# A change to a kernel

A Trainium2 kernel in raw Bass. Each change is traced through the code before it is run; then its result is given, and at the end why.

## The inputs

From the reference program:

~~~python
D_MODEL = 2048
BATCH = 1
SEQ = 256
DEPTH = 2
HEAD_DIM = 128
ATTN_WIDTH = D_MODEL // 2
N_Q_HEADS = ATTN_WIDTH // HEAD_DIM
N_KV_HEADS = max(1, N_Q_HEADS // 4)
GQA_GROUP = N_Q_HEADS // N_KV_HEADS
KV_WIDTH = N_KV_HEADS * HEAD_DIM
WINDOW = 128
BLOCK = 128
GMLP_WIDTH = D_MODEL - ATTN_WIDTH
GMLP_HEAD_DIM = 128
N_GMLP_HEADS = GMLP_WIDTH // GMLP_HEAD_DIM
CHUNK = 128
IN_WIDTH = ATTN_WIDTH + 2 * KV_WIDTH + 2 * GMLP_WIDTH
D_FF = 5632
CONV_WIDTH = 3
ROPE_THETA = 10000.0
EPS = 1e-6
MASK_VALUE = -1e30
DEPTH_2 = 1
ATTN_HEAD_DIM = 64
D_ATTN = D_MODEL // 2
N_ATTN_HEADS = D_ATTN // ATTN_HEAD_DIM
ROT_DIM = ATTN_HEAD_DIM // 4
ROPE_THETA_2 = 500000.0
DILATED_PATTERNS = ((128, 1), (512, 4), (2048, 16))
ATTN_BLOCK = 128
SSM_HEAD_DIM = 64
D_SSM = D_MODEL // 2
N_SSM_HEADS = D_SSM // SSM_HEAD_DIM
SSM_GROUPS = 4
SSM_STATE = 128
CONV_WIDTH_2 = 4
SSD_CHUNK = 128
D_CONV = D_SSM + 2 * SSM_GROUPS * SSM_STATE
DT_MIN = 1e-3
DT_MAX = 1e-1
D_MIX = D_ATTN + D_SSM
def setup_inputs(seed=0):
    out = dict(first_inputs(seed))
    for name, value in second_inputs(seed + 1).items():
        if name != "x":
            out[name + "_2"] = value
    return out
def setup_inputs(seed=0):
    import zlib
    import numpy as np
    out = dict(_drawn_inputs(seed))
    spreads = {}
    factors = {'q_norm_g': 7.435,
     'k_norm_g': 7.569,
     'sink': 8.0,
     'sgu_ln_g': 8.0,
     'sgu_ln_b': 8.0,
     'b_s': 6.525,
     'attn_out_g': 4.281,
     'sgu_out_g': 4.956,
     'norm2_g': 4.859,
     'conv_b': 8.0,
     'g_mix_2': 3.328,
     'g_q_2': 8.0,
     'g_k_2': 8.0,
     'g_attn_out_2': 6.392,
     'conv_b_2': 4.388,
     'd_skip_2': 18.049,
     'g_ssm_out_2': 6.296,
     'g_cross_2': 8.0,
     'g_mem_2': 8.0,
     'g_cq_2': 8.0,
     'g_ck_2': 8.0,
     'g_mlp_2': 12.584}
    for name, (base, spread) in spreads.items():
        noise = np.random.default_rng([zlib.crc32(name.encode()), seed]).standard_normal(out[name].shape)
        drawn = base * np.exp(spread * noise) if base else spread * noise
        out[name] = jnp.asarray(drawn.astype(out[name].dtype))
    for name, factor in factors.items():
        out[name] = (out[name] * factor).astype(out[name].dtype)
    return out
~~~

## The kernel

This version passes the check below. Parts that the changes do not touch are left out, as marked.

~~~python
import math
from contextlib import ExitStack, contextmanager
import numpy as np
import concourse.bass as bass
from concourse import mybir
F32 = mybir.dt.float32
F32R = mybir.dt.float32r
I32 = mybir.dt.int32
ALU = mybir.AluOpType
ACT = mybir.ActivationFunctionType
AX_X = mybir.AxisListType.X
P = 128
T = 256
TB = T // P
D = 2048
KC = D // P
LAYERS = 2
# ... lines 18 to 29 left out
SSM_HEADS, SSM_GROUPS = 16, 4
# ... lines 31 to 33 left out
CROSS_HEADS = 4
UP1, DOWN = 8, 4
UP2 = 4
LAYER_PIECES = IN1 + KC + BLOCKS1 * (UP1 + DOWN)
P_IN, P_OUT, P_FF = 0, IN1, IN1 + KC
P_IN2 = LAYERS * LAYER_PIECES
P_OUT2 = P_IN2 + IN2
P_KV = P_OUT2 + KC
P_CQ = P_KV + CROSS_HEADS
P_CV = P_CQ + CROSS_HEADS
P_CO = P_CV + CROSS_HEADS
# ... lines 45 to 60 left out
SQUARED, SUMMED = 4, 3
PREPS = 3 * KC
W_IN2 = 0
W_KV = W_IN2 + IN2
W_CQ = W_KV + CROSS_HEADS
W_CV = W_CQ + CROSS_HEADS
W_END = W_CV + CROSS_HEADS
LAYER_SUMS = 8 + 4 * BLOCKS1
S_OUT2 = LAYERS * LAYER_SUMS + 1
# ... lines 70 to 72 left out
UPS2 = LAYERS * (BLOCKS1 - 1)
UPC2 = 2 * LAYERS * BLOCKS1
def build(nc, x, xT, weights, wdt, params1, params2, consts, consts1, conv_rows, ln_rows, gain_rows, w_s, b_s, mem, positions, out):
    ctx = ExitStack()
    with ctx:
        sem = lambda name: ctx.enter_context(nc.semaphore(name))
        place = {"at": nc.sbuf_base + (-nc.sbuf_base) % 32}
        def at(name, shape, dt, offset):
            return nc.alloc_sbuf_tensor_at(name, [P, *shape], dt, offset=offset)
        def fixed(name, shape, dt=F32):
            t = at(name, shape, dt, place["at"])
            place["at"] += -(-4 * int(np.prod(shape)) // 32) * 32
            return t
        w_hi = fixed("w_hi", [W_SLOTS, PIECE], F32R)
        w_lo = fixed("w_lo", [W_SLOTS, PIECE], F32R)
# ... lines 88 to 95 stand in the diff
        AR = place["at"]
        assert place["at"] == AR
        arena = fixed("arena", [IN2, T])
        SQ = place["at"]
        sqa = fixed("square_sums", [2, T])
        sqt = fixed("squares", [2, T])
        bst = fixed("b_s_sb", [P])
        soft = fixed("softmax_small", [2, 6, 8])
        factors = fixed("factors", [2, T])
        nrm, rstd = factors[:, 0], factors[:, 1]
        ms = fixed("mean_square", [T])
        root = fixed("root", [T])
        tmp = fixed("newton", [T])
        cst = fixed("consts_sb", [NK])
        cs2 = fixed("cos_sin_2", [2, T])
        prm2 = fixed("params2_sb", [NP2 + 1])
        tk = fixed("token_factors", [4, 8])
        sst = fixed("x_square_sums", [TB, 4])
# ... lines 114 to 121 stand in the diff
        assert 4 * (LAYERS * NP1 + KC) <= KB
        gr = at("gate_tokens", [TB, 512], F32, AA)
        ur = at("up_tokens", [TB, 512], F32, AA + 4 * KB)
        prev = [at(n, [TB, 512], F32, AA + (8 + 4 * i) * KB) for i, n in enumerate(("gate_prev", "up_prev"))]
# ... lines 126 to 131 left out
        sq_x = at("sq_x", [KC, T], F32, AR + 16 * KB)
# ... lines 133 to 138 left out
        fixed("side", [10, T])
        rows = [at(n, [4, 512], F32, o) for n, o in (("gate_rows", AA + 24 * KB), ("up_rows", SK))]
        pt1 = at("pt1", [TB, 4, T], F32, SK)
        kvt = at("key_value_tokens", [TB, 512], F32, AR + 42 * KB)
        qt = [at(f"query_tokens{g}", [TB, 512], F32, AR + (G1 + 4 * g) * KB) for g in range(2)]
        qr = [at(f"roped_queries{g}", [TB, 512], F32, AR + (U1 + 4 * g) * KB) for g in range(2)]
        head_sq = at("head_squares", [20, P], F32, HA)
        tables = [at("query_tables", [2, TB, P], F32, AR + 46 * KB)]
        gain_sb = at("gain_rows_sb", [4, P], F32, AR + V1 * KB)
        gv = at("gate_values", [TB, 1024], F32, AR + G1 * KB)
        gu = at("gate_units", [TB, 1024], F32, AR + U1 * KB)
        ln_gain = at("ln_gain_rows", [1024], F32, AR + K1 * KB)
        ln_bias = at("ln_bias_rows", [1024], F32, AR + 28 * KB)
        gsm = fixed("gate_sums", [4, TB])
# ... lines 153 to 156 left out
        qf2 = fixed("query_factors", [4, HEADS2 * TB])
# ... lines 158 to 162 left out
        dtf = fixed("dt_biased", [T])
        arow = fixed("a_rows", [T])
        dtt = fixed("dt_tokens", [2, TB, SSM_HEADS])
        nat = fixed("neg_a_tokens", [TB, SSM_HEADS])
# ... lines 167 to 171 left out
        vt2 = at("vt2", [TB, 8 * P], F32, AR + V2 * KB)
        dec = at("decay", [2, 4, 3 * P], F32, AR + K2 * KB)
        cbm = at("cbm", [SSM_GROUPS, 3 * P], F32, AR + (XBC2 + 8) * KB)
        dtr = at("dt_rows", [4, T], F32, HA)
        rot_g2 = at("rot_gains_2", [2, P], F32, AR + Z2 * KB)
        cos_g2 = at("cos_gains_2", [2, T], F32, AR + (Z2 + 1) * KB)
        sq_y = at("sq_y", [8, T], F32, AR + K2 * KB)
        mem_sb = at("mem_sb", [KC, T], F32, AR + 32 * KB)
        pr3 = at("proj3", [12, T], F32, AR + 32 * KB)
        vt3 = at("vt3", [TB, 4 * P], F32, AR + 44 * KB)
# ... lines 182 to 187 left out
        ps = ctx.enter_context(nc.psum_tensor("ps", [P, 8, 512], F32))
# ... lines 189 to 204 left out
        prm_in = sem("prm_in")
        sgu_w_in = sem("sgu_w_in")
        mem_in = sem("mem_in")
        hi_done = sem("hi_done")
# ... lines 209 to 214 stand in the diff
        x_squared = sem("x_squared")
        x_tokens_in, wdt_in, wdt_hi_done, wdt_ready = (sem(n) for n in ("x_tokens_in", "wdt_in", "wdt_hi_done", "wdt_ready"))
        first_squares, gains_in, ones_in, second_half_in = (
            sem(n) for n in ("first_squares", "gains_in", "ones_in", "second_half_in"))
# ... lines 219 to 229 left out
        x_summed = sem("x_summed")
# ... lines 231 to 287 left out
        def _(sp):
# ... lines 289 to 299 left out
            with sp.Fori(1, PIECES // W_SLOTS) as i:
                for s in range(W_SLOTS):
                    piece = weights[sp.snap(W_SLOTS * i + s)]
                    sp.wait_ge(acc_done, W_SLOTS * i + (s + 1 - W_SLOTS))
# ... lines 304 to 311 left out
        def _(pool):
# ... lines 313 to 320 left out
            def add_squares(squared, summed, i, src, norm=None):
# ... lines 322 to 329 left out
                G.tensor_tensor(sqa[:], sqa[:], sqt[:], ALU.add).then_inc(x_summed, 1)
                pool.wait_ge(x_summed, summed + i)
            pool.wait_ge(acc_done, 4)
            pool.dma_start(xs[:], x.rearrange("(b p) d -> p b d", p=P)).then_inc(x_tokens_in, 16)
            for l in range(LAYERS):
                P0, N0, SQ0, SU0 = l * LAYER_PIECES, l * NORMS + 1, l * SQUARED, l * SUMMED + 1
                pool.wait_ge(acc_done, P0)
# ... lines 337 to 339 left out
                pool.wait_ge(acc_done, P0 + 4)
# ... lines 341 to 346 left out
                for i in range(4):
                    pool.wait_ge(heads_copied, 2 * l + i // 2 + 1)
                    add_squares(SQ0, SU0, i, proj[:, Q1 + 2 * i:Q1 + 2 * i + 2])
# ... lines 350 to 361 left out
                pool.wait_ge(acc_done, l * LAYER_PIECES + P_FF)
# ... lines 363 to 376 left out
            N0, SQ0, SU0 = LAYERS * NORMS + 1, LAYERS * SQUARED, LAYERS * SUMMED + 1
# ... lines 378 to 383 left out
            for part, (c0, dst) in enumerate(((K2, sq_k2), (Q2, sq_q2))):
                G.tensor_tensor(dst[:], proj[:, c0:c0 + 8], over(cos_g2[:, 1 - part], 8), ALU.mult).then_inc(qk_cos, 1)
            for n in range(4):
                pool.wait_ge(heads_copied, LAYERS * 2 + n + 1)
                add_squares(SQ0, SU0, n, proj[:, Q2 + 2 * n:Q2 + 2 * n + 2], N0 - 1)
            pool.wait_ge(act_ready, KC + LAYERS * PREPS + KC)
# ... lines 390 to 395 left out
            for i in range(8):
                add_squares(SQ0 + 4, SU0 + 3, i, mem_sb[:, 2 * i:2 * i + 2], N0 + 2)
        @block.tensor
# ... lines 399 to 415 stand in the diff
                for s in range(3):
                    if sums is not None and s == 0:
# ... lines 418 to 427 stand in the diff
            def tokens(p, s, acts, c0, bank, first=True, last=True):
                pe.wait_ge(w_ready, p + 1)
                for b in range(TB):
                    o = ps[:, bank + b, :]
                    for c in range(4):
                        a_hi, a_lo = (a[:, c0 + c, b * P:(b + 1) * P] for a in acts)
                        hi, lo = w_hi[:, s, c * 512:(c + 1) * 512], w_lo[:, s, c * 512:(c + 1) * 512]
                        mm(o, a_hi, hi, start=first and c == 0, stop=False)
                        mm(o, a_lo, hi, start=False, stop=False)
                        end = mm(o, a_hi, lo, start=False, stop=last and c == 3)
                end.then_inc(acc_done, 1)
            def halved_tokens(p, acts, bank):
                for c in range(4):
                    if c % 2 == 0:
                        pe.wait_ge((half_ready, w_ready)[c // 2], p + 1)
                    for b in range(TB):
                        a_hi, a_lo = (a[:, 4 * p + c, b * P:(b + 1) * P] for a in acts)
                        hi, lo = w_hi[:, p, c * 512:(c + 1) * 512], w_lo[:, p, c * 512:(c + 1) * 512]
                        mm(ps[:, bank + b, :], a_hi, hi, start=p == 0 and c == 0, stop=False)
                        mm(ps[:, bank + b, :], a_lo, hi, start=False, stop=False)
                        end = mm(ps[:, bank + b, :], a_hi, lo, start=False, stop=False)
                end.then_inc(acc_done, 1)
# ... lines 450 to 455 left out
            def x_quarter(j, sums, ready):
                pe.wait_ge(added, sums)
                pe.wait_ge(act_ready, ready)
                turned(4 + 2 * (j % 2), xs, j).then_inc(x_turned, 1)
            def total(n, o, sq, chunks):
                pe.wait_ge(squares_ready, n)
                for c in range(chunks):
                    last = mm(o, ones, sq[:, c], start=c == 0, stop=c == chunks - 1)
                last.then_inc(sums_ready, 1)
            def total_pairs(bank, summed):
                pe.wait_ge(x_summed, summed)
                for c in range(2):
                    last = mm(ps[:, bank, 0:T], ones, sqa[:, c], start=c == 0, stop=c == 1)
                last.then_inc(sums_ready, 1)
            def token_sums(bank, summed):
                pe.wait_ge(x_summed, summed)
                for b in range(TB):
                    for c in range(2):
                        last = mm(ps[:, bank, b:b + 1], sqa[:, c, b * P:(b + 1) * P], ones[:, 0:1],
                                  start=c == 0, stop=c == 1)
                last.then_inc(sums_ready, 1)
            def per_head(n, o, sq, chunks, per_row=1, base=K_SEL):
                pe.wait_ge(squares_ready, n)
                for c in range(chunks):
# ... lines 480 to 484 left out
                    last = mm(o, pick, sq[:, c], start=c == 0, stop=c == chunks - 1)
                last.then_inc(sums_ready, 1)
            def mixed(p, group, acts, ready=None):
                for q in range(2):
                    if ready is not None:
                        pe.wait_ge(act_ready, ready + 4 * q + 4)
                    tokens(p + q, (p + q) % W_SLOTS, acts, 4 * q, 2 * (group % 2), q == 0, q == 1)
            def spread(r, bank, rows):
                for i, c in enumerate(rows):
                    last = mm(ps[:, bank + i // 2, i % 2 * T:(i % 2 + 1) * T],
                              ident[0:16, c:c + 1].to_broadcast([16, P]), r[0:16, :], start=True, stop=True)
                last.then_inc(spread_ready, 1)
            def spread_halves(r, bank, chunks):
                for c in range(chunks):
                    for h in range(2):
                        last = mm(ps[64 * h:64 * h + 64, bank + c // 2, c % 2 * T:(c % 2 + 1) * T],
# ... lines 501 to 503 left out
            def scores(n, bank, tiles):
                for i, (q, k) in enumerate(tiles):
                    for b in range(TB):
                        last = mm(ps[:, bank + i, b * T:(b + 1) * T], q[:, b * P:(b + 1) * P], k,
# ... lines 508 to 683 left out
            def dt_products():
                pe.wait_ge(wdt_ready, 1)
                for c in range(KC):
                    hi, lo = (w[:, c * SSM_HEADS:c * SSM_HEADS + P] for w in (wdt_hi, wdt_lo))
# ... lines 688 to 699 left out
            def running_sums():
                pe.wait_ge(dtt_copied, 1)
                mm(ps[0:16, 5, 0:T], dtt[:, 1, 0], tri[:, 0:T], start=True, stop=False)
                mm(ps[0:16, 5, P:T], dtt[:, 1, 1], tri[:, T:T + P], start=False, stop=True).then_inc(a_ready, 1)
# ... lines 704 to 731 left out
            def values_transposed():
                pe.wait_ge(probsT_copied, B0 + 1)
                pe.wait_ge(acc_free, 4 + W_IN2 + XBC2)
# ... lines 735 to 768 left out
            def group_products():
                pe.wait_ge(cv_silu, 16)
                pe.wait_ge(xdt_ready, 1)
                for g in range(SSM_GROUPS):
                    bT, cT = proj[:, XBC2 + 8 + g], proj[:, XBC2 + 12 + g]
                    mm(ps[:, 4 + g, 0:T], bT[:, 0:P], cT, start=True, stop=True)
                    last = mm(ps[:, 4 + g, T:T + P], bT[:, P:T], cT[:, P:T], start=True, stop=True)
                last.then_inc(cb_ready, 1)
            def inputs_transposed():
# ... lines 778 to 780 left out
                for kb in range(TB):
                    for c in range(8):
                        o = kb * 8 * P + c * P
                        last = nc.tensor.transpose(ps[:, 4 + o // 512, o % 512:o % 512 + P],
                                                   proj[:, XBC2 + c, kb * P:(kb + 1) * P], ident)
                last.then_inc(xT_ready, 1)
            def spread_a(g):
# ... lines 788 to 791 left out
                for i in range(4):
                    h = 4 * g + i
                    last = mm(ps[:, 4 + i // 2, i % 2 * T:(i % 2 + 1) * T],
                              ident[0:16, h:h + 1].to_broadcast([16, P]), arow[0:16, :], start=True, stop=True)
                last.then_inc(abc_ready, 1)
            def state_heads(g):
# ... lines 798 to 800 left out
                for i in range(4):
                    h = 4 * g + i
                    o = ps[64 * (i % 2):64 * (i % 2) + 64, 6 + g % 2, i // 2 * T:(i // 2 + 1) * T]
                    mm(o, xdt[:, 0, h * 64:(h + 1) * 64], dec[:, g % 2, i, 0:T], start=True, stop=False)
                    last = mm(o[:, P:T], xdt[:, 1, h * 64:(h + 1) * 64], dec[:, g % 2, i, T:T + P],
                              start=False, stop=True)
                last.then_inc(y_ready, 1)
            def steps(m):
# ... lines 809 to 862 left out
                    spread_a(3)
                elif m == 46:
                    state_heads(2)
# ... lines 866 to 876 stand in the diff
            for j in range(4):
                if j < 2:
                    pe.wait_ge(acc_free, W_IN2 + 4 + IN2 - 2 + 2 * j)
                else:
                    pe.wait_ge(added, S_OUT2 + j - 1)
                mixed(P_OUT2 + 2 * j, j, M_IN, A0 + KC if j == 0 else None)
# ... lines 883 to 886 left out
                    pe.wait_ge(skipped, 4)
                    spread(dtf, 6, range(4))
            for j in range(4):
# ... lines 890 to 915 stand in the diff
                for b in range(TB):
                    last = mm(ps[:, 7, 2 * h + b:2 * h + b + 1], sq3[:, h, b * P:(b + 1) * P], ones[:, 0:1],
                              start=True, stop=True)
            last.then_inc(sums_ready, 1)
            pe.wait_ge(qk_normed, 2)
            for h in range(CROSS_HEADS):
                if h == CROSS_HEADS - 1:
                    pe.wait_ge(ms_ready, N0 + 7)
                for b in range(TB):
# ... lines 925 to 932 stand in the diff
                    last = nc.tensor.transpose(ps[:, bank, (col + kb) * P:(col + kb + 1) * P],
                                               pr3[:, 8 + c, kb * P:(kb + 1) * P], ident)
                return last
            def cross_heads(hs):
                for i in hs:
                    for kb in range(TB):
                        last = mm(ps[:, 4 + i, 0:T], vt3[:, kb, i * P:(i + 1) * P], pt3[:, kb, i],
                                  start=kb == 0, stop=kb == TB - 1)
# ... lines 941 to 951 stand in the diff
            value_turned(3, 2, 0).then_inc(vT_ready, 1)
            pe.wait_ge(vt_copied, 3)
            cross_heads([2])
            pe.wait_ge(vt_copied, 4)
            cross_heads([3])
            for j in range(4):
                if j >= 2:
                    pe.wait_ge(added, S_CO + j - 1)
                if j == 0:
                    pe.wait_ge(w_ready, P_CO + 1)
                    pe.wait_ge(acc_free, 4 + W_END)
                    for c in range(4):
                        pe.wait_ge(co_ready, max(c, 1))
                        for b in range(TB):
                            a_hi, a_lo = (a[:, c, b * P:(b + 1) * P] for a in A_IN)
                            hi, lo = w_hi[:, 0, c * 512:(c + 1) * 512], w_lo[:, 0, c * 512:(c + 1) * 512]
                            mm(ps[:, b, :], a_hi, hi, start=c == 0, stop=False)
                            mm(ps[:, b, :], a_lo, hi, start=False, stop=False)
                            last = mm(ps[:, b, :], a_hi, lo, start=False, stop=c == 3)
                    last.then_inc(acc_done, 1)
                else:
                    tokens(P_CO + j, j, A_IN, 0, 2 * (j % 2))
                if j:
                    x_quarter(j - 1, S_CO + j, A0 + 4 * KC + 4 * max(j - 2, 0))
            H0 = LAYERS * BLOCKS1
# ... lines 977 to 979 left out
            def step2(b, par, first=False):
                p = P_FF2 + UP2 + (b - 1) * (UP2 + DOWN)
                for q in range(4):
                    tokens(p + q, q, B_IN, 4 * q, 4, q == 0, q == 3)
# ... lines 984 to 993 left out
            for q in range(4):
                pe.wait_ge(act_ready, A0 + 4 * KC + 4 * q + 4)
                tokens(P_FF2 + q, q, B_IN, 4 * q, 0, q == 0, q == 3)
# ... lines 997 to 1007 left out
        def _(act):
            A = nc.scalar.activation
            step = Chain(act, act_step)
            def split(p, s):
                act.wait_ge(raw_in[s], 4 * (p - s) + 16)
                A(w_hi[:, s], w_raw[:, s], ACT.Identity).then_inc(hi_done, 1)
            def rounded(dst, src, gain):
                return A(dst, src, ACT.Identity, scale=gain)
# ... lines 1016 to 1031 left out
            def softmax_scaled(n, s, buf):
                act.wait_ge(shares_ready, n + 1)
                for i in range(4):
                    for b in range(TB):
                        tile = s[:, i, b * T:(b + 1) * T]
                        last = A(tile, tile, ACT.Identity, scale=buf[:, 5, 2 * i + b:2 * i + b + 1])
                last.then_inc(probs_ready, 1)
            def copy_probs(n, bank, dst):
                act.wait_ge(probsT_ready, n + 1)
                A(dst[:], psb(bank, 8), ACT.Identity).then_inc(probsT_copied, 1)
            def copy_heads(n, bank, dst, chunks):
                act.wait_ge(heads_ready, n + 1)
                A(dst, psb(bank, chunks), ACT.Identity).then_inc(heads_copied, 1)
# ... lines 1045 to 1061 left out
            A(w_hi[:, 0, 0:half], w_raw[:, 0, 0:half], ACT.Identity).then_inc(half_hi, 1)
            act.wait_ge(gains_in, 16)
            first_gain = lambda c: prm1[:, C_N1 + c:C_N1 + c + 1]
            for j in range(4):
                act.wait_ge(x_in[j], 16)
                prep(act_hi, x_fm, range(4 * j, 4 * j + 4), first_gain)
                if j == 0:
                    act.wait_ge(raw_in[0], 16)
                    A(w_hi[:, 0, half:], w_raw[:, 0, half:], ACT.Identity).then_inc(hi_done, 1)
                elif j == 1:
                    act.wait_ge(second_half_in, 16)
                    A(w_hi[:, 1, 0:half], w_raw[:, 1, 0:half], ACT.Identity).then_inc(half_hi, 1)
                    act.wait_ge(raw_in[1], 16)
                    A(w_hi[:, 1, half:], w_raw[:, 1, half:], ACT.Identity).then_inc(hi_done, 1)
# ... lines 1076 to 1079 left out
            def tick(p, s):
                split(p + AHEAD, (s + AHEAD) % W_SLOTS)
            for l in range(LAYERS):
# ... lines 1083 to 1086 left out
                def tokens_copied(g):
                    act.wait_ge(acc_done, P0 + 4 * g + 4)
# ... lines 1089 to 1104 left out
                def features_copied(g):
                    act.wait_ge(qk_turned, 3 * l + g + 1)
                    dst, bank, n = ((K1, 6, 2), (Q1, 6, 4), (Q1 + 4, 4, 4))[g]
                    A(proj[:, dst:dst + n], psb(bank, n), ACT.Identity).then_inc(qk_features, 1)
                def gelu(g):
                    act.wait_ge(acc_done, P0 + G1 + 4 * g + 4)
# ... lines 1111 to 1130 left out
                def sgu_hi():
                    act.wait_ge(acc_done, P0 + IN1)
                    act.wait_ge(sgu_turned, l + 1)
                    for c in range(8):
                        src = ps[:, 4 + c // 2, c % 2 * T:(c % 2 + 1) * T]
                        rounded(act_hi[:, c], src, g1(C_SG + c)).then_inc(act_hi_done, 1)
# ... lines 1137 to 1139 left out
                def attention_hi(cs):
                    act.wait_ge(heads_copied, l * 2 + 2)
                    for c in cs:
                        rounded(mix_hi[:, c], proj[:, Q1 + c], g1(C_AG + c)).then_inc(act_hi_done, 1)
# ... lines 1144 to 1205 left out
                for m in range(1, KC):
# ... lines 1207 to 1214 left out
                    elif m >= 11:
                        x_hi(X0, (m - 11) // 2, actb_hi, ffn_gain)
                F0, U0, H0, T0, D1 = P0 + P_FF, 2 * l * BLOCKS1, l * BLOCKS1, l * (BLOCKS1 - 1), D0 + 8
                col = lambda c, half, t: g1(C_CONV + (2 * c + half) * 4 + t)
                def copy(b, half, p):
                    act.wait_ge(acc_done, p)
# ... lines 1221 to 1224 left out
                    for t in range(TB):
                        last = A((gr, ur)[half][:, t], ps[:, 2 * half + t, :], ACT.Identity, scale=r_x[:, t:t + 1])
                    last.then_inc(up_copied, 1)
                def base(half):
                    act.wait_ge(halves_turned, 2 * l + half + 1)
                    for c in range(4):
                        last = A((ga, ua)[half][:, c], ps[:, 4 + 2 * half + c // 2, c % 2 * T:(c % 2 + 1) * T], ACT.Identity,
# ... lines 1232 to 1239 left out
                def hidden_hi(b, par):
                    act.wait_ge(up_turned, T0 + b + 1)
                    A(h_hi[:, par], psb(6, 4), ACT.Identity).then_inc(h_hi_done, 1)
                def last_hidden_hi():
                    act.wait_ge(h_ready, H0 + BLOCKS1)
                    A(h_hi[:, 0], hm[:], ACT.Identity).then_inc(h_hi_done, 1)
# ... lines 1246 to 1272 left out
                x_hi(X0, 3, actb_hi, ffn_gain)
# ... lines 1274 to 1290 left out
                for j in range(2, 5):
                    tick(P2 - 4 + j, j % 4)
                    x_hi(X0 + 4, j - 2, act_hi, next_gain)
                    x_squared(2 * l + 1, j - 1, D2 + j)
                tick(P2 + 1, 1)
                x_hi(X0 + 4, 3, act_hi, next_gain)
# ... lines 1297 to 1302 stand in the diff
                step(A(prm2[0:16, NP2:NP2 + 1], prm2[0:16, E_ALOG:E_ALOG + 1], ACT.Exp))
                A(dtr[0:16, 1], dtr[0:16, 1], ACT.Ln, bias=1.0).then_inc(softplus_out, 1)
            def query_key_squares2():
                act.wait_ge(acc_free, 4 + W_IN2 + V2)
                act.wait_ge(dtT_ready, 1)
                A(sq_q2[:], proj[:, Q2:Q2 + 8], ACT.Square).then_inc(squares_ready, 1)
                A(sq_k2[:], proj[:, K2:K2 + 8], ACT.Square).then_inc(squares_ready, 1)
                root_of(N0, dst=qf2[:, 1], src=qf2[:, 0])
                root_of(N0 + 1, slice(0, 32))
            def conv_last_tap(c):
                act.wait_ge(acc_free, W_IN2 + XBC2 + c + 5)
                if c >= 2:
                    act.wait_ge(cv_silu, c - 1)
                A(cv[:, c % 2], proj[:, XBC2 + c], ACT.Identity, scale=e(E_CONV + 5 * c + 3),
                  bias=e(E_CONV + 5 * c + 4)).then_inc(cv_base, 1)
            def conv_silu(c):
                act.wait_ge(cv_done, c + 1)
                A(proj[:, XBC2 + c], cv[:, c % 2], ACT.Silu).then_inc(cv_silu, 1)
            def silu_z(c):
                act.wait_ge(acc_free, W_IN2 + Z2 + c + 5)
                A(proj[:, Z2 + c], proj[:, Z2 + c], ACT.Silu).then_inc(z_silu, 1)
# ... lines 1324 to 1326 left out
            def attention_hi2(cs):
                act.wait_ge(heads_copied, B0 + 4)
                act.wait_ge(probsT_ready, B0 + 4)
                for c in cs:
                    rounded(mix_hi[:, c], proj[:, Q2 + c], e(E_AG + c)).then_inc(act_hi_done, 1)
# ... lines 1332 to 1334 left out
            heads2 = lambda n: copy_heads(B0 + n, 4, proj[:, Q2 + 2 * n:Q2 + 2 * n + 2], 2)
# ... lines 1336 to 1339 left out
            def steps(m):
# ... lines 1341 to 1384 left out
                    decays(1)
                elif m == 44:
                    decays(2)
# ... lines 1388 to 1393 stand in the diff
                if XBC2 < m <= XBC2 + 16:
                    conv_last_tap(m - XBC2 - 1)
                if m > Z2:
                    silu_z(m - Z2 - 1)
                steps(m)
# ... lines 1399 to 1413 stand in the diff
                A(sq_y[:, cols], y2[:, cols], ACT.Square).then_inc(squares_ready, 1)
            tick(P_OUT2 + 1, 1)
            root_of(N0 + 3, slice(0, 16))
            act.wait_ge(acc_done, P_IN2 + IN2)
            tick(P_OUT2 + 2, 2)
            tick(P_OUT2 + 3, 3)
            tick(P_OUT2 + 4, 0)
            for c in range(8):
                if c % 2 == 0:
                    act.wait_ge(mixed_ready, c // 2 + 1)
                rounded(act_hi[:, c], y2[:, c], e(E_SG + c)).then_inc(act_hi_done, 1)
            def memory_input(m):
                rounded(actb_hi[:, m], mem_sb[:, m], e(E_MEM + m)).then_inc(act_hi_done, 1)
            for m in range(5, KC):
                tick(P_OUT2 + m, m % 4)
                if m >= 8:
                    act.wait_ge(mem_in, 16 * (m // 2 - 3))
                    memory_input(2 * m - 16)
                    memory_input(2 * m - 15)
                if m >= 10 and m % 2 == 0:
                    x_squared(4, m // 2 - 5, S_OUT2 + m // 2)
# ... lines 1435 to 1465 stand in the diff
                A(act_hi[:, hs], ps[:, 4:8, 0:T][:, hs], ACT.Identity).then_inc(co_hi_done, 1)
            H0 = LAYERS * BLOCKS1
            mlp_gain = lambda c: e(E_MLP + c)
            tick(P_CO, 0)
            tick(P_CO + 1, 1)
            x_squared(5, 0, S_CO + 1)
            for j in range(2, 5):
                tick(P_CO + j, j % 4)
                x_hi(20, j - 2, actb_hi, mlp_gain)
                x_squared(5, j - 1, S_CO + j)
            tick(P_FF2 + 1, 1)
            x_hi(20, 3, actb_hi, mlp_gain)
            x_root_of(5)
            def copy2(b, p, bank):
                act.wait_ge(acc_done, p)
# ... lines 1481 to 1483 left out
            def hidden2(b, par):
# ... lines 1485 to 1488 left out
                A(h_hi[:, par], hm[:], ACT.Identity).then_inc(h_hi_done, 1)
# ... lines 1490 to 1510 left out
        def _(dve):
# ... lines 1512 to 1518 left out
            def inverse_root(k, o, y, dim, rows=slice(0, P), bufs=(ms, root, tmp)):
                ms, root, tmp = bufs
                dve.wait_ge(sums_ready, k + 1)
                ts(ms[rows], o, 1.0 / dim, EPS, ALU.mult, ALU.add).then_inc(ms_ready, 1)
# ... lines 1523 to 1526 left out
                return stt(y[rows], tmp[rows], 1.5, y[rows], ALU.add, ALU.mult)
# ... lines 1528 to 1531 left out
            A_IN, B_IN = (act_hi, act_lo), (actb_hi, actb_lo)
# ... lines 1533 to 1539 left out
            def x_mean(n):
                dve.wait_ge(x_squares, 8 * n + 8)
                step(V.tensor_reduce(tk[:, 2, 0:2], sst[:], AX_X, ALU.add))
                ts(tk[:, 0, 0:2], tk[:, 2, 0:2], 1.0 / D, EPS, ALU.mult, ALU.add).then_inc(x_ms, 1)
            def x_inverse(n):
# ... lines 1545 to 1548 left out
                stt(r_x, tk[:, 2, 0:2], 1.5, r_x, ALU.add, ALU.mult).then_inc(x_factors, 1)
# ... lines 1550 to 1556 left out
                V.tensor_copy(dst, ps[:, 7, 0:T]).then_inc(row_copied, 1)
                dve.wait_ge(row_copied, k + 1)
            def token_root(k, y):
                cols = {0: slice(2, 4), 1: slice(4, 6)}[y]
# ... lines 1561 to 1568 stand in the diff
                    dst = xs[:, b, 512 * j:512 * j + 512]
                    last = stt(dst, ps[:, 2 * (j % 2) + b, :], r[:, b:b + 1], dst, ALU.mult, ALU.add)
                last.then_inc(added, 1)
            def add_plain(p, j):
                dve.wait_ge(acc_done, p + 1)
                dst, bank = xs[:, :, 512 * j:512 * j + 512], 2 * (j % 2)
                tt(dst, dst, ps[:, bank:bank + 2, :], ALU.add).then_inc(added, 1)
            def softmax_max(n, bank, s, buf, factors, mask=None, sink=None):
                dve.wait_ge(scores_ready, n + 1)
                src = ps[:, bank:bank + 4, :]
                for i in range(4):
                    for b in range(TB):
                        cols = slice(b * T, (b + 1) * T)
                        if mask is None:
                            last = ts(s[:, i, cols], src[:, i, cols], factors(i, b), None, ALU.mult)
                        else:
                            last = stt(s[:, i, cols], src[:, i, cols], factors(i, b), mask[:, cols], ALU.mult, ALU.add)
# ... lines 1586 to 1593 left out
            def softmax_norm(n, buf, sink=False):
                dve.wait_ge(exps_ready, n + 1)
                if sink:
                    step(tt(buf[:, 1], buf[:, 1], buf[:, 3], ALU.add))
                V.reciprocal(buf[:, 5], buf[:, 1]).then_inc(shares_ready, 1)
            def roped(c0, n, sin, cos_half, bank, part):
                q = proj[:, c0:c0 + n]
                dve.wait_ge(qk_rotated, part)
                dve.wait_ge(qk_cos, part)
                step(tt(q, psb(bank, n), over(sin, n), ALU.mult))
                tt(q, q, cos_half, ALU.add).then_inc(qk_roped, 1)
            def tick(p, s):
                split(p + AHEAD, (s + AHEAD) % W_SLOTS)
            for bank in range(4):
                V.memset(soft[:, 0, bank, 0:1], 0.0).then_inc(acc_free, 1)
# ... lines 1609 to 1614 left out
            for j in range(4):
                dve.wait_ge(x_in[j], 16)
                prep(4 * j, A_IN, lambda c: x_fm[:, c], range(4 * j, 4 * j + 4), first_gain)
# ... lines 1618 to 1627 left out
            for j in range(1, 4):
                dve.wait_ge(first_squares, j + 1)
                step(tt(sq_x[:, 0:4], sq_x[:, 0:4], sq_x[:, 4 * j:4 * j + 4], ALU.add))
            tt(sqa[:], sq_x[:, 0:2], sq_x[:, 2:4], ALU.add).then_inc(x_summed, 1)
            for l in range(LAYERS):
# ... lines 1633 to 1636 left out
                def rope_tables():
# ... lines 1638 to 1640 left out
                    for part in range(2):
                        for i, col in enumerate((J_COS, J_SIN)):
                            src = cst1[:, col:col + T].rearrange("p (b d) -> p b d", d=P)
                            last = tt(tables[part][:, i], src, over(gain_sb[:, 2 * part + i], TB), ALU.mult)
                    step(last)
                def roped_heads(g):
                    dve.wait_ge(acc_done, P0 + 4 * g + 4)
# ... lines 1648 to 1656 left out
                    last = tt(dst, dst, turn[:], ALU.add)
# ... lines 1658 to 1661 left out
                def head_means(g):
                    cols = (slice(16, 20), slice(0, 8), slice(8, 16))[g]
                    dve.wait_ge(qkv_copied, 3 * l + g + 1)
                    ts(qf2[:, 0, cols], qf2[:, 2, cols], 1.0 / P, EPS, ALU.mult, ALU.add).then_inc(head_ms, 1)
# ... lines 1666 to 1692 left out
                def gate_variance():
                    dve.wait_ge(ln_squares, l + 1)
                    ts(tk[:, 0, 6:8], tk[:, 2, 6:8], 1.0 / 1024, EPS, ALU.mult, ALU.add).then_inc(ln_ms, 1)
# ... lines 1696 to 1705 left out
                def gate_bias():
                    tt(gv[:], gv[:], over(ln_bias, TB), ALU.add).then_inc(vn_ready, 1)
                def attention_factor():
                    token_root(N0, 0)
                def sgu_mean():
                    dve.wait_ge(sgu_squares, l + 1)
                    ts(tk[:, 0, 4:6], gsm[:, 3], 1.0 / 1024, EPS, ALU.mult, ALU.add).then_inc(sgu_ms, 1)
                def sgu_lo():
                    for c in range(8):
# ... lines 1715 to 1717 left out
                        stt(act_lo[:, c], src, g1(C_SG + c), hi_of(act_hi[:, c]), ALU.mult, ALU.subtract).then_inc(act_ready, 1)
# ... lines 1719 to 1914 left out
            def rotation_tables():
# ... lines 1916 to 1930 left out
                for part, col in enumerate((E_QG, E_KG)):
                    ts(rot_g2[:, part], rot2, e(col), None, ALU.mult)
                    ts(cos_g2[:, part], cs2[:, 0], e(col), None, ALU.mult).then_inc(gains_ready, 1)
# ... lines 1934 to 1962 left out
            def conv_taps(c):
# ... lines 1964 to 1968 left out
                stt(cv[:, c % 2, 3:T], x[:, 0:T - 3], e(E_CONV + 5 * c), cv[:, c % 2, 3:T],
                    ALU.mult, ALU.add).then_inc(cv_done, 1)
# ... lines 1971 to 2089 left out
            def times_z(cols, groups):
                dve.wait_ge(skipped, groups)
                dve.wait_ge(z_silu, cols.stop)
                tt(y[:, cols], y[:, cols], proj[:, Z2:Z2 + 8][:, cols], ALU.mult).then_inc(y_done, 1)
# ... lines 2094 to 2150 left out
            stt(pr3[:, 4:8], pr3[:, 4:8], gains, psb(4, 4), ALU.mult, ALU.mult).then_inc(qk_normed, 1)
# ... lines 2152 to 2171 left out
            for i, hs in enumerate((slice(0, 2), slice(2, 3), slice(3, 4))):
                dve.wait_ge(co_hi_done, i + 1)
                tt(act_lo[:, hs], ps[:, 4:8, 0:T][:, hs], hi_of(act_hi[:, hs]), ALU.subtract).then_inc(co_ready, 1)
# ... lines 2175 to 2275 left out
    at = 0
# ... lines 2277 to 2288 left out
        for part in ffn_pieces(up, deep_pieces(a["w_down"][l])):
# ... lines 2290 to 2301 left out
    for part in ffn_pieces(up, deep_pieces(a["w_down_2"][0])):
# ... lines 2303 to 2337 left out
~~~

## The check

Each version is built for the chip and then run in the instruction-level simulator with its race detector on. The run must end, and the outputs must be finite and agree with the reference within bounds. A version can fail by a data race, a semaphore race, a deadlock, NaN or inf, wrong values, a read of memory that it has not written, or a refusal by the build. The simulator fills memory that was never written with NaN and refuses most reads of bytes that still belong to an earlier tile.

## Change 1, to the kernel above

~~~diff
--- before.py
+++ after.py
@@ -88,8 +88,8 @@
         w_raw = at("w_raw", [W_SLOTS, PIECE], F32, place["at"] - 4 * W_SLOTS * PIECE)
         xs = fixed("x_stream", [TB, D])
         AA = place["at"]
-        act_hi = fixed("act_hi", [KC, T], F32R)
-        act_lo = fixed("act_lo", [KC, T], F32R)
+        acts = fixed("acts", [KC, 2, T], F32R)
+        act_hi, act_lo = acts[:, :, 0], acts[:, :, 1]
         HA = place["at"]
         h_hi = fixed("h_hi", [2, 4, T], F32R)
         h_lo = fixed("h_lo", [2, 4, T], F32R)
@@ -114,8 +114,8 @@
         assert place["at"] <= nc.sbuf_usable_end, (place["at"], nc.sbuf_usable_end)
         KB = 1024
         proj = arena
-        actb_hi = at("actb_hi", [KC, T], F32R, AR)
-        actb_lo = at("actb_lo", [KC, T], F32R, AR + 16 * KB)
+        actsb = at("actsb", [KC, 2, T], F32R, AR)
+        actb_hi, actb_lo = actsb[:, :, 0], actsb[:, :, 1]
         cst1 = at("consts1_sb", [NJ], F32, AR + 32 * KB)
         wst = at("w_s_sb", [8, P], F32, AR + 37 * KB)
         prm1 = at("params1_sb", [LAYERS * NP1 + KC], F32, AR + 41 * KB)
@@ -209,6 +209,7 @@
         w_ready = sem("w_ready")
         acc_done = sem("acc_done")
         acc_free = sem("acc_free")
+        low_copied, halves_summed = sem("low_copied"), sem("halves_summed")
         act_hi_done = sem("act_hi_done")
         act_ready = sem("act_ready")
         squares_ready = sem("squares_ready")
@@ -399,17 +400,15 @@
         def _(pe):
             mm = nc.tensor.matmul
             A_IN, B_IN = (act_hi, act_lo), (actb_hi, actb_lo)
-            def wide(p, w, s, acts, ready=None, chunks=range(KC)):
+            def wide(p, w, s, pairs, ready=None, chunks=range(KC)):
                 pe.wait_ge(w_ready, p + 1)
                 pe.wait_ge(acc_free, w + 1)
-                o = ps[:, s, 0:T]
                 for c in chunks:
                     hi, lo = w_hi[:, s, c * P:(c + 1) * P], w_lo[:, s, c * P:(c + 1) * P]
                     if ready is not None:
                         pe.wait_ge(act_ready, ready + c + 1)
-                    mm(o, hi, acts[0][:, c], start=c == 0, stop=False)
-                    mm(o, hi, acts[1][:, c], start=False, stop=False)
-                    last = mm(o, lo, acts[0][:, c], start=False, stop=c == KC - 1)
+                    mm(ps[:, s, :], hi, pairs[:, c], start=c == 0, stop=False)
+                    last = mm(ps[:, s, T:2 * T], lo, pairs[:, c, 0], start=False, stop=c == KC - 1)
                 if chunks[-1] == KC - 1:
                     last.then_inc(acc_done, 1)
             def opening(p, w, ready, sums=None, turn=None):
@@ -418,10 +417,10 @@
                         pe.wait_ge(added, sums - 1)
                     elif sums is not None and s == 2:
                         turn()
-                    wide(p + s, w + s, s, A_IN, ready if s == 0 else None, range(8))
+                    wide(p + s, w + s, s, acts, ready if s == 0 else None, range(8))
                 for part in range(8, KC, 4):
                     for s in range(3):
-                        wide(p + s, w + s, s, A_IN, ready if s == 0 else None, range(part, part + 4))
+                        wide(p + s, w + s, s, acts, ready if s == 0 else None, range(part, part + 4))
             def factor_row(n):
                 pe.wait_ge(diag_ready, n + 1)
                 mm(ps[:, 7, 0:T], ones, tmp[:], start=True, stop=True).then_inc(row_ready, 1)
@@ -866,11 +865,11 @@
                 elif m == 47:
                     state_heads(3)
             def piece2(m):
-                wide(P_IN2 + m, W_IN2 + m, m % 4, A_IN)
+                wide(P_IN2 + m, W_IN2 + m, m % 4, acts)
                 steps(m)
             opening(P_IN2, W_IN2, A0, S_OUT2, lambda: x_quarter(3, S_OUT2, A0 + 8))
             factor_row(0)
-            wide(P_IN2 + 3, W_IN2 + 3, 3, A_IN)
+            wide(P_IN2 + 3, W_IN2 + 3, 3, acts)
             dt_products()
             for m in range(4, IN2):
                 piece2(m)
@@ -890,26 +889,26 @@
                 pe.wait_ge(added, S_OUT2 + 3 + j)
                 mixed(P_OUT2 + 8 + 2 * j, j, A_IN, A0 + KC + 8 if j == 0 else None)
             pe.wait_ge(added, S_CO - 1)
-            wide(P_KV, W_KV, 0, B_IN, ready=A0 + 2 * KC)
+            wide(P_KV, W_KV, 0, actsb, ready=A0 + 2 * KC)
             total_pairs(7, SU0 + 10)
-            wide(P_KV + 1, W_KV + 1, 1, B_IN)
+            wide(P_KV + 1, W_KV + 1, 1, actsb)
             pe.wait_ge(added, S_CO)
             x_quarter(0, S_CO, A0 + 3 * KC)
             pe.wait_ge(ms_ready, N0 + 5)
             x_quarter(1, S_CO, A0 + 3 * KC)
-            wide(P_KV + 2, W_KV + 2, 2, B_IN)
+            wide(P_KV + 2, W_KV + 2, 2, actsb)
             x_quarter(2, S_CO, A0 + 3 * KC + 4)
-            wide(P_KV + 3, W_KV + 3, 3, B_IN)
+            wide(P_KV + 3, W_KV + 3, 3, actsb)
             x_quarter(3, S_CO, A0 + 3 * KC + 8)
-            wide(P_CQ, W_CQ, 0, A_IN, ready=A0 + 3 * KC)
+            wide(P_CQ, W_CQ, 0, acts, ready=A0 + 3 * KC)
             factor_row(1)
             per_head(S0 + 5, ps[0:16, 6, 0:T], sq3[:, 4:8], 4)
-            wide(P_CQ + 1, W_CQ + 1, 1, A_IN)
-            wide(P_CQ + 2, W_CQ + 2, 2, A_IN)
+            wide(P_CQ + 1, W_CQ + 1, 1, acts)
+            wide(P_CQ + 2, W_CQ + 2, 2, acts)
             pe.wait_ge(rows_ready, 3)
             spread(dtf, 4, range(4))
-            wide(P_CQ + 3, W_CQ + 3, 3, A_IN)
-            wide(P_CV, W_CV, 0, B_IN)
+            wide(P_CQ + 3, W_CQ + 3, 3, acts)
+            wide(P_CV, W_CV, 0, actsb)
             pe.wait_ge(squares_ready, S0 + 6)
             pe.wait_ge(row_copied, 2)
             for h in range(CROSS_HEADS):
@@ -925,8 +924,8 @@
                     last = mm(ps[:, 4 + h, b * T:(b + 1) * T], pr3[:, h, b * P:(b + 1) * P], pr3[:, 4 + h],
                               start=True, stop=True)
             last.then_inc(scores_ready, 1)
-            wide(P_CV + 1, W_CV + 1, 1, B_IN)
-            wide(P_CV + 2, W_CV + 2, 2, B_IN)
+            wide(P_CV + 1, W_CV + 1, 1, actsb)
+            wide(P_CV + 2, W_CV + 2, 2, actsb)
             def value_turned(c, bank, col):
                 pe.wait_ge(acc_free, 4 + W_CV + c + 1)
                 for kb in range(TB):
@@ -941,11 +940,11 @@
                 last.then_inc(heads_ready, 1)
             value_turned(0, 0, 0)
             value_turned(1, 0, 2).then_inc(vT_ready, 1)
-            wide(P_CV + 3, W_CV + 3, 3, B_IN, chunks=range(8))
+            wide(P_CV + 3, W_CV + 3, 3, actsb, chunks=range(8))
             pe.wait_ge(negmax_ready, B0 + 5)
             probs_T(B0 + 4, 4, s_x[:, 0])
             value_turned(2, 1, 0).then_inc(vT_ready, 1)
-            wide(P_CV + 3, W_CV + 3, 3, B_IN, chunks=range(8, KC))
+            wide(P_CV + 3, W_CV + 3, 3, actsb, chunks=range(8, KC))
             pe.wait_ge(probsT_copied, B0 + 5)
             pe.wait_ge(vt_copied, 2)
             cross_heads(range(2))
@@ -1297,6 +1296,9 @@
                 x_root_of(2 * l + 1)
             N0, A0, B0 = LAYERS * NORMS + 1, LAYERS * PREPS, LAYERS * 2
             e = lambda col: prm2[:, col:col + 1]
+            def low_half(p, s, dst):
+                act.wait_ge(acc_done, p + 1)
+                A(dst, ps[:, s, T:2 * T], ACT.Identity).then_inc(low_copied, 1)
             def softplus_parts():
                 act.wait_ge(softplus_in, 1)
                 step(A(dtr[0:16, 1], dtr[0:16, 1], ACT.Exp))
@@ -1388,6 +1390,7 @@
                 elif m == 45:
                     decays(3)
             def piece2(m):
+                low_half(P_IN2 + m, m % 4, proj[:, m])
                 tick(P_IN2 + m, m % 4)
                 if XBC2 + 1 < m <= XBC2 + 17:
                     conv_silu(m - XBC2 - 2)
@@ -1399,15 +1402,18 @@
             act.wait_ge(wdt_in, 16)
             A(wdt_hi[:, 0:256], wdt_sb[:], ACT.Identity)
             A(wdt_hi[:, 256:], wdt_sb[:, 0:112], ACT.Identity).then_inc(wdt_hi_done, 1)
+            for m in range(2):
+                low_half(P_IN2 + m, m % 4, proj[:, m])
             for m in range(2, 16):
                 if m < 8:
                     piece2(m)
                 else:
+                    low_half(P_IN2 + m, m % 4, proj[:, m])
                     tick(P_IN2 + m, m % 4)
             for m in range(16, IN2):
                 piece2(m)
+            tick(P_OUT2, 0)
             silu_z(7)
-            tick(P_OUT2, 0)
             y2 = proj[:, XBC2:XBC2 + 8]
             for n, cols in enumerate((slice(0, 6), slice(6, 8))):
                 act.wait_ge(y_done, n + 1)
@@ -1435,31 +1441,44 @@
             cross_gain = lambda c: e(E_CROSS + c)
             tick(P_KV, 0)
             x_squared(4, 3, S_CO)
+            act.wait_ge(x_summed, LAYERS * SUMMED + 11)
+            low_half(P_KV, 0, pr3[:, 4])
             tick(P_KV + 1, 1)
             root_of(N0 + 4)
+            low_half(P_KV + 1, 1, pr3[:, 5])
             tick(P_KV + 2, 2)
             x_hi(16, 0, act_hi, cross_gain)
             x_hi(16, 1, act_hi, cross_gain)
             x_root_of(4)
+            low_half(P_KV + 2, 2, pr3[:, 6])
             tick(P_KV + 3, 3)
             x_hi(16, 2, act_hi, cross_gain)
+            low_half(P_KV + 3, 3, pr3[:, 7])
             tick(P_CQ, 0)
             x_hi(16, 3, act_hi, cross_gain)
             act.wait_ge(acc_free, 4 + W_CQ)
             A(sq3[:, 4:8], pr3[:, 4:8], ACT.Square).then_inc(squares_ready, 1)
+            low_half(P_CQ, 0, pr3[:, 0])
             tick(P_CQ + 1, 1)
             root_of(N0 + 5, slice(0, 16))
+            low_half(P_CQ + 1, 1, pr3[:, 1])
             tick(P_CQ + 2, 2)
+            low_half(P_CQ + 2, 2, pr3[:, 2])
             tick(P_CQ + 3, 3)
+            low_half(P_CQ + 3, 3, pr3[:, 3])
             tick(P_CV, 0)
             act.wait_ge(acc_free, 4 + W_CV)
             A(sq3[:, 0:4], pr3[:, 0:4], ACT.Square).then_inc(squares_ready, 1)
+            low_half(P_CV, 0, pr3[:, 8])
             root_of(N0 + 6, dst=qf2[:, 1, 0:8], src=qf2[:, 0, 0:8])
             tick(P_CV + 1, 1)
+            low_half(P_CV + 1, 1, pr3[:, 9])
             softmax_exps(B0 + 4, s_x[:, 0], soft[:, 0])
             softmax_scaled(B0 + 4, s_x[:, 0], soft[:, 0])
+            low_half(P_CV + 2, 2, pr3[:, 10])
             tick(P_CV + 2, 2)
             copy_probs(B0 + 4, 4, pt3[:].rearrange("p a b t -> p (a b) t"))
+            low_half(P_CV + 3, 3, pr3[:, 11])
             tick(P_CV + 3, 3)
             for i, hs in enumerate((slice(0, 2), slice(2, 3), slice(3, 4))):
                 act.wait_ge(heads_ready, B0 + 5 + i)
@@ -1561,8 +1580,11 @@
                 bufs = tuple(tk[:, i, cols] for i in range(3))
                 step(inverse_root(k, ps[:, 7, 0:2], tk[:, 3, cols], 1024, bufs=bufs))
             def evac_scaled(p, s, dst, factors=rstd):
-                dve.wait_ge(acc_done, p + 1)
-                tt(dst, ps[:, s, 0:T], factors, ALU.mult).then_inc(acc_free, 1)
+                w = p - P_IN2 if p < P_OUT2 else W_KV + p - P_KV
+                dve.wait_ge(low_copied, w + 1)
+                tt(dst, ps[:, s, 0:T], dst, ALU.add).then_inc(halves_summed, 1)
+                dve.wait_ge(halves_summed, w + 1)
+                tt(dst, dst, factors, ALU.mult).then_inc(acc_free, 1)
             def add_scaled(p, j, r):
                 dve.wait_ge(acc_done, p + 1)
                 for b in range(TB):
~~~

### Trace

1. Hunks in diff order.
- `acts` [KC,2,T] replaces two [KC,T] buffers at AA. `act_hi`/`act_lo` become strided views, still 32 KiB.
- `actsb` does the same at AR..AR+32 KiB.
- New semaphores `low_copied` and `halves_summed`.
- `wide` goes from three 256-column matmuls per chunk to one of 512 and one of 256, on banks 0..3. Its callers, `opening` included, pass `acts` or `actsb`.
- ACT gains `low_half`, for IN2 pieces into `proj[:, m]` and for KV, CQ and CV into `pr3`.
- `tick(P_OUT2, 0)` moves ahead of `silu_z(7)`, and a wait on `x_summed` is added.
- DVE's `evac_scaled` now adds two halves, waits, then scales.

2. Arithmetic of `wide`. Chunk 0, bank s: `mm(ps[:, s, :], hi, pairs[:, c], start=c == 0...)` clears the whole bank's bits and overwrites 512 columns. Columns 0:256 hold hi·a_hi and 256:512 hold hi·a_lo. `mm(ps[:, s, T:2 * T], lo, pairs[:, c, 0], start=False...)` finds the bits set and adds lo·a_hi. Chunk 7 adds likewise. Chunk 15 ends with the `acc_done` increment on the last matmul. The two halves sum to the former three products. The Trainium skill's PSUM page gives exactly this bit rule. Output is 512 fp32, one bank, and the moving operand is 512 columns, both at the stated limit.

3. Does columns 0:T never getting `stop=True` matter? The PSUM page says `last_mm` has no effect on the bits. `running_sums` also has `stop=True` only on a matmul over `P:T` of a group opened over `0:T`. No numerical fault follows. `pairs[:, c]` is [P,2,256] against an output [P,512]: element counts agree and the run is contiguous (step 256 over 256 elements). The shape check of `mm` is not printed.

4. Who else touches columns T:2T of banks 0..3? P_KV in bank 0 follows `pe.wait_ge(added, S_CO - 1)`, which covers group j=2 of `mixed` (banks 0,1). P_KV+2 in bank 2 follows `added >= S_CO`. `value_turned(1, 0, 2)` writes bank 0 columns 256:512 and first waits `acc_free` for CV+1, so CV+0 was evacuated. `value_turned(2, 1, 0)` waits for CV+2, and `value_turned(3, 2, 0)` for CV+3. In `opening`, s=0 waits `sums - 1` and s=2 runs `turn`. Whole-bank clears hit nothing live.

5. Bank release. ACT reads T:2T after `acc_done >= p + 1`. DVE waits `low_copied >= w + 1`, reads 0:T, then increments `halves_summed`, then `acc_free`. PE reuses a bank only on `acc_free >= w + 1`, which implies evacuation of w-4. ACT and DVE are therefore ordered on the bank, and the next PE write follows both. First trip w=0: value 1. Middle w=24: 25. KV0: p=P_KV gives w=W_KV=IN2. P_KV, P_CQ and P_CV are consecutive, so CV3 gives W_END-1. ACT calls low halves for m=0,1, then 2..15, then 16.., then KV, CQ, CV: one each, in w order. Counts match.

6. The in-place DVE pair: `tt(dst, ps.., dst, ALU.add)` then a wait on `halves_summed` before `tt(dst, dst, factors...)`. The Vector page warns that its DRAIN is no read-after-write fence. The wait supplies one. Only one PSUM input is used.

7. Does `pr3` overwrite memory data early? `mem_sb` is AR+32..48 KiB and `pr3` AR+32..44. Pool reads `mem_sb` in `add_squares(SQ0 + 4, SU0 + 3, i, ...)`. The last, i=7, reaches SU0+10 = LAYERS*SUMMED+11, exactly the added ACT wait. DVE's reads for the low parts precede `act_ready`, which P_KV awaits, and `low_half` awaits `acc_done` of P_KV. Closed.

8. Do the interleaved layouts overlap live aliases? `acts` chunks 0..7 now fill AA..AA+16 KiB and 8..15 fill AA+16..32. `gate_rows` at AA+24 KiB falls on chunks 12..15, unused by the output projection. `gr`, `ur` and the previous rows belong to the feed-forward, which reads `B_IN`. Is `mix_hi` inside the upper activation chunks? `attention_hi` does not wait for `acc_done` of the input projection while `sgu_hi` does, so `mix_hi` does not appear to lie there. Its declaration is not printed.

9. `memory_input(c)` now writes AR+2c KiB, so chunks 12..15 meet `y2` (XBC2=24, AR+24..32). Chunk 12 comes at m=14, after weight splits that need output pieces beyond 8, and those need `act_ready` for the low parts made from `y2`. `sq_y` was consumed before `root_of(N0 + 3)` passed. Closed as far as printed.

10. ACT now writes `proj[:, m]` where DVE formerly did. For Z2=40, `rot_g2` and `cos_g2` sit there. `low_half(40)` needs `acc_done` of piece 40, hence `acc_free` showing evacuation of piece 36. Query and key rotation belongs to pieces 0..15 and their heads, before that. The place of `sq_q2` and `sq_k2` is left out, so an overlap with XBC2 pieces cannot be settled.

11. Deadlock: evacuation m now needs every ACT item before `low_half(m)`. `conv_last_tap(c)` at m=c+25 waits `acc_free >= W_IN2 + XBC2 + c + 5` = m+4, evacuation m-1, whose low half is done. `conv_silu(m - 26)` comes after `low_half(m)`. `silu_z(m - 41)` waits for evacuation m-1, already supplied. `query_key_squares2` waits for evacuation 15, then blocks in `root_of(N0)`. Whether DVE makes that mean before evacuating a later piece is in left-out lines.

12. The tail. KV0's low half precedes `root_of(N0 + 4)`, and PE sums before KV1. CQ0's low half precedes `root_of(N0 + 5)`, and `per_head` precedes CQ1. CV0 is copied before `root_of(N0 + 6)`. CV1 is copied before `softmax_exps`, and PE issues CV1 after the scores. CV2 is copied before `copy_probs`, while `probs_T` follows `value_turned(1)`, which needs evacuation of CV1 only. CV3's second half needs `value_turned(2)`, so evacuation of CV2, already served. No printed cycle. `tick(P_OUT2, 0)` before `silu_z(7)` loosens a dependency.

13. Weighing. Counts, bank use, bits and the memory alias all close. What remains is an unseen DVE order against ACT's new blocking copies (deadlock), or an unseen scratch alias (race). The riskiest new access is ACT's early write into `pr3`, closed by `act.wait_ge(x_summed, LAYERS * SUMMED + 11)`. The forecast is that the version passes.

Verdict before the run: it passes the check (chance of passing: 70 in 100).

### Result

The version passed the check. It also gave the right result on a Trainium2 chip.

## Why change 1 passed

A near version failed with a data race:

~~~text
RaceCondition: Single-core race (core 0)
WRITE(proj3_131) without proper synchronization with prior op READ(mem_sb_130) which is Pool instruction #262, but this WRITE is only synchronized with Pool instructions through #254.
Prior Instruction I-603 :  PL TensorTensor wait:S[x_summed]>=11 out=[dt.float32@squares_58_set:[[512, 128], [1, 512]]] in=[dt.float32@mem_sb_130_set+1024:[[4096, 128], [1, 512]], dt.float32@mem_sb_130_set+1024:[[4096, 128], [1, 512]]] op=AluOpType.mult  update:S[x_squared]++1
[cut]
~~~

From that version to this one:

~~~diff
--- before.py
+++ after.py
@@ -1442,4 +1442,5 @@
             tick(P_KV, 0)
             x_squared(4, 3, S_CO)
+            act.wait_ge(x_summed, LAYERS * SUMMED + 11)
             low_half(P_KV, 0, pr3[:, 4])
             tick(P_KV + 1, 1)
@@ -1469,6 +1470,6 @@
             act.wait_ge(acc_free, 4 + W_CV)
             A(sq3[:, 0:4], pr3[:, 0:4], ACT.Square).then_inc(squares_ready, 1)
+            low_half(P_CV, 0, pr3[:, 8])
             root_of(N0 + 6, dst=qf2[:, 1, 0:8], src=qf2[:, 0, 0:8])
-            low_half(P_CV, 0, pr3[:, 8])
             tick(P_CV + 1, 1)
             low_half(P_CV + 1, 1, pr3[:, 9])
~~~

`mem_sb` and `pr3` both start at `AR + 32 * KB`, so `pr3[:, 4]` is the memory of `mem_sb` chunk 4. Pool reads that chunk in `add_squares(SQ0 + 4, SU0 + 3, i, mem_sb[:, 2 * i:2 * i + 2], ...)` at i=2. `low_half(P_KV, 0, pr3[:, 4])` waits on `acc_done` for P_KV, and PE issues that piece before `total_pairs(7, SU0 + 10)`. So `acc_done` says nothing of Pool's square sums.

In this version `act.wait_ge(x_summed, LAYERS * SUMMED + 11)` comes first. With LAYERS 2 and SUMMED 3 that is 17, equal to SU0 + 10 and to `summed + i` for i=7, the last pair. All of these Pool reads of `mem_sb` are then finished before ACT's write.

The near version lacks the line. Its message names a write to `proj3_131` against Pool's read of `mem_sb_130` at element offset 1024, which is 4 × 256: chunk 4, i=2. The write was ordered only through Pool #254, the read is #262. Before the change only DVE wrote `dst`, multiplied by a factor; likely its wait for the memory factor gave the order, but those lines are left out.

The rule, from the message: a write to aliased bytes must be ordered after every read of them. The near diff also moves `low_half(P_CV, 0, pr3[:, 8])`; that move alone is not run.

The trace in hindsight. Step 7 decided it: it found the shared bytes, the last Pool sum i=7 and the matching wait value, 17 on recount, and step 13 named this as the riskiest access. Step 8 on `mix_hi`, step 10 on `sq_q2` and on the rotation tables being done with before piece 40, and step 11 on DVE's order rested on left-out lines or guesses. The pass settles in the simulator that no race or deadlock arises there; the chip run showed a right result, which does not by itself prove every ordering. Step 3's open shape check of `mm` is settled too: the build took the operands.

To carry over. When a copy of a matmul result moves to another engine and no longer depends on a computed factor, check which tensors share the destination's bytes and that the new writer waits for their last reader on every engine.
